# A change to a kernel

A Trainium2 kernel in raw Bass. Each change is traced through the code before it is run; then its result is given, and at the end why.

## The inputs

From the reference program:

~~~python
D_MODEL = 1024
BATCH = 1
SEQ = 512
DEPTH = 2
N_EVEN = (DEPTH + 1) // 2
N_ODD = DEPTH // 2
D_FF = 2816
POOL_WINDOWS = (2, 4, 8, 16)
POOL_GROUPS = len(POOL_WINDOWS)
POOL_DIM = D_MODEL // 2
POOL_GROUP_DIM = POOL_DIM // POOL_GROUPS
MLA_HEADS = 8
QK_NOPE_DIM = D_MODEL // 16
QK_ROPE_DIM = D_MODEL // 32
QK_HEAD_DIM = QK_NOPE_DIM + QK_ROPE_DIM
V_HEAD_DIM = D_MODEL // 16
Q_LORA_RANK = 3 * D_MODEL // 8
KV_LORA_RANK = D_MODEL // 4
ROPE_THETA = 10000.0
Q_BLOCK = 128
MIX_IN_EVEN = POOL_DIM + Q_LORA_RANK + KV_LORA_RANK + QK_ROPE_DIM
MIX_OUT_EVEN = POOL_DIM + MLA_HEADS * V_HEAD_DIM
CONV_DIM = D_MODEL
CONV_WIDTH = 3
NORM_EPS = 1e-6
DEPTH_2 = 1
MIX_WIDTH = D_MODEL
FNET_WIDTH = MIX_WIDTH // 2
FNET_GROUPS = 4
FNET_GROUP_DIM = FNET_WIDTH // FNET_GROUPS
HEAD_DIM = 64
N_Q_HEADS = (MIX_WIDTH - FNET_WIDTH) // HEAD_DIM
N_KV_HEADS = 2
GQA_GROUP = N_Q_HEADS // N_KV_HEADS
ATTN_WIDTH = N_Q_HEADS * HEAD_DIM
KV_WIDTH = N_KV_HEADS * HEAD_DIM
GRID_W = 64
def setup_inputs(seed=0):
    out = dict(first_inputs(seed))
    for name, value in second_inputs(seed + 1).items():
        if name != "x":
            out[name + "_2"] = value
    return out
def setup_inputs(seed=0):
    import zlib
    import numpy as np
    out = dict(_drawn_inputs(seed))
    spreads = {}
    factors = {'a_q_a_norm': 8.0,
     'a_kv_a_norm': 5.697,
     'a_q_head_norm': 8.0,
     'a_k_head_norm': 8.0,
     'ffn1_norm_2': 4.35,
     'mix_norm_2': 3.957,
     'fnet_b_2': 29.45,
     'q_norm_2': 8.0,
     'k_norm_2': 8.0,
     'ffn2_norm_2': 4.732}
    for name, (base, spread) in spreads.items():
        noise = np.random.default_rng([zlib.crc32(name.encode()), seed]).standard_normal(out[name].shape)
        drawn = base * np.exp(spread * noise) if base else spread * noise
        out[name] = __import__('jax').numpy.asarray(drawn.astype(out[name].dtype))
    for name, factor in factors.items():
        out[name] = (out[name] * factor).astype(out[name].dtype)
    return out
~~~

## The kernel

This version passes the check below. Parts that the changes do not touch are left out, as marked.

~~~python
from contextlib import ExitStack
import numpy as np
import concourse.bass as bass
from concourse import mybir
from concourse.alu_op_type import AluOpType as ALU
F = mybir.dt.float32
R = mybir.dt.float32r
ACT = mybir.ActivationFunctionType
AX = mybir.AxisListType.X
T = 512
D = 1024
KT = D // 128
# ... lines 13 to 44 left out
    def wait_ge(self, event, name):
        if name is HERE:
            value = event.n
        elif isinstance(name, int):
            value = name
        elif self.counting:
            value = event.value.get(name, 1)
        else:
            value = event.value[name]
        if value > self.seen.get(event, 0):
            self.seen[event] = value
            self.e.wait_ge(event.sem, value)
class Counting:
    def wait_ge(self, *a, **k):
        return self
# ... lines 60 to 63 left out
def bc(ap, axis, shape):
    return ap.unsqueeze(axis).to_broadcast(shape)
def rows_of(w, k0, k1, n0, n1):
    return w[k0:k1, n0:n1].rearrange("(k p) n -> p k n", p=min(128, k1 - k0))
def chunks(w, k0, k1, n0, n1, per=None):
    n = n1 - n0
    per = per or min(4, CAP // n)
    got = []
    for k in range(k0, k1, per * 128):
        top = min(k1, k + per * 128)
        full, rest = divmod(top - k, 128)
        cut = k + full * 128
        assert rest in (0, 64)
        moves = [(0, (0, n), 0, rows_of(w, k, cut, n0, n1))] if full else []
        if rest:
            moves += [(row, (0, n), full, rows_of(w, cut, top, n0, n1)) for row in (0, 64)]
        got.append((moves, n, full + (rest > 0)))
    return got
def chunks_down(w, f):
    return [c for n0, n1, per in DOWN for c in chunks(w, 0, f, 128 * n0, 128 * n1, per)]
def chunks_ffn(wg, wu, wd, first=False):
    f, got = wg.shape[1], []
    for n0 in range(0, f // 256 * 256, 256):
        n1 = n0 + 256
        if first and n0 == 0:
            got += [c for k0, k1 in FIRST for c in chunks(wg, k0, k1, 0, 256, 4)]
            got += chunks(wu, 0, D, 0, 256, 4)
            continue
        got += chunks(wg, 0, D, n0, n1, 4) + chunks(wu, 0, D, n0, n1, 4)
    if f % 256:
        n0, n1 = f - 192, f - 64
        got += chunks(wg, 0, D, n0, n1, 8) + chunks(wu, 0, D, n0, n1, 8)
        got.append(([(0, (0, 64), 0, rows_of(wg, 0, D, n1, f)), (0, (64, 128), 0, rows_of(wu, 0, D, n1, f))], 128, KT))
    return got + chunks_down(wd, f)
def weight_stream(a):
    got = []
    got += chunks_ffn(a["ffn1_w_gate"][0], a["ffn1_w_up"][0], a["ffn1_w_down"][0], True)
    wi = a["a_w_in"][0]
    for n0, n1 in ((0, 256), (256, 512), (896, 1024), (1024, 1184), (512, 768), (768, 896)):
        got += chunks(wi, 0, D, n0, n1, 8 if n1 - n0 == 128 else 4)
    got += chunks(a["a_w_pool"][0].rearrange("g c d -> (g c) d"), 0, 512, 0, 128)
    for n0 in (0, 512):
        got += chunks(a["a_w_kv_up"][0], 0, 256, n0, n0 + 512)
    got += chunks(a["a_w_q_up"][0], 0, 384, 0, 288)
    got += chunks(a["a_w_out"][0], 0, 512, 0, 256)
    for n0, n1 in ((288, 576), (576, 768)):
        got += chunks(a["a_w_q_up"][0], 0, 384, n0, n1)
    for k0 in (0, 512):
        for n0 in range(256 if k0 == 0 else 0, D, 256):
            got += chunks(a["a_w_out"][0], k0, k0 + 512, n0, n0 + 256)
    for w in ("ffn2", "ffn1"):
        l = 0 if w == "ffn2" else 1
        got += chunks_ffn(a[w + "_w_gate"][l], a[w + "_w_up"][l], a[w + "_w_down"][l])
    for m in range(KT):
        for part in (1, 2, 0):
            n0 = part * D + m * 128
            got += chunks(a["c_w_in"][0], 0, D, n0, n0 + 128, 8)
# ... lines 121 to 128 stand in the diff
    for k0 in (0, 512):
        for n0 in range(0, D, 256):
            got += chunks(a["w_out_2"], k0, k0 + 512, n0, n0 + 256)
    got += chunks_ffn(a["ffn2_w_gate_2"], a["ffn2_w_up_2"], a["ffn2_w_down_2"])
    return got
def build(nc, a, out):
    ctx = ExitStack()
    with ctx:
# ... lines 137 to 139 left out
        def sb(name, shape, dt):
            size = 4 * int(np.prod(shape[1:]))
            at = -(-(place[0] - 128) // 256) * 256 + 128 if size >= 512 else -(-place[0] // 32) * 32
            place[0] = at + size
            return nc.alloc_sbuf_tensor_at(name, shape, dt, offset=at)
        mm, whi, act, wlo, dve, pool = (Event(sem(n)) for n in ("mm", "whi", "act", "wlo", "dve", "pool"))
        raw_in = [Event(sem(f"raw_in{i}")) for i in range(N_RAW)]
        par_in, gain_in, out_in = Event(sem("par_in")), Event(sem("gain_in")), Event(sem("out_in"))
        x_in = [Event(sem(f"x_in{t}")) for t in range(KT)]
        X = sb("X", [128, KT, T], F)
        Xh = sb("Xh", [128, KT, T], R)
        Xl = sb("Xl", [128, KT, T], R)
# ... lines 152 to 156 left out
        gain0 = sb("gain0", [128, KT], F)
# ... lines 158 to 161 left out
        half = sb("half", [128, 32], F)
# ... lines 163 to 170 left out
        banks = [ctx.enter_context(nc.psum_tensor(f"bank{i}", [128, 512], F)) for i in range(8)]
# ... lines 172 to 179 left out
        def part_of(n, bufs):
            _, width, nk = stream[n]
            return bufs[n % N_RAW][:, 0:nk * width]
        def views(n):
            _, width, nk = stream[n]
# ... lines 185 to 221 left out
        gRB = sb("g_RB", [128, 8, T], R)
        gKT = sb("g_KT", [128, 2, 2, T], R)
        gVh, gVl = (sb(n, [128, 4, 2, 2, 64], R) for n in ("g_Vh", "g_Vl"))
        gABh, gABl = (sb(n, [128, 4, 4, 128], R) for n in ("g_ABh", "g_ABl"))
# ... lines 226 to 228 left out
        gqtm = sb("g_qtm", [128, 4, 8, 2, 64], F)
        gktm = sb("g_ktm", [128, 4, 2, 2, 64], F)
        gP6 = [sb(f"g_P{i}", [128, T], F) for i in range(6)]
        gtabs = sb("g_tabs", [128, 4, 4, 64], F)
# ... lines 233 to 235 left out
        gssq, gvq, grq, gsc = (sb(n, [128, 4, 8], F) for n in ("g_ssq", "g_vq", "g_rq", "g_sc"))
# ... lines 237 to 278 left out
        class BankRing:
            def __init__(self, free):
                self.free_banks = list(free)
            def take(self, name, among=range(8)):
                bank_of[name] = next(b for b in self.free_banks if b in among)
                self.free_banks.remove(bank_of[name])
                return bank_of[name]
            def free(self, name):
                self.free_banks.append(bank_of[name])
# ... lines 288 to 294 left out
        def tensor_program(e, w):
# ... lines 296 to 298 left out
            def take(b, name):
                before, held[b] = held.get(b), name
                for event in (act, dve):
                    if ("read", before) in event.value:
                        w.wait_ge(event, ("read", before))
                return banks[b]
# ... lines 305 to 311 left out
            def mm3(o, lh, ll, rh, rl, start, stop, *names):
                e.matmul(o, ll, rh, start=start, stop=False)
                e.matmul(o, lh, rl, start=False, stop=False)
                i = e.matmul(o, lh, rh, start=False, stop=stop)
                if names:
                    i.then_inc(mm.up(*names), 1)
# ... lines 318 to 322 left out
            def proj(outs, widths, kt, hi, lo, ready, hooks, half=False):
                into = [take(*o) for o in outs]
                k = 0
                while k < kt:
                    n, h, l, nk = chunk()
                    for kk in range(nk):
                        last = k + kk == kt - 1
                        ready(k + kk)
                        for m, wd in enumerate(widths):
                            sl = slice(sum(widths[0:m]), sum(widths[0:m + 1]))
                            names = [outs[m][1]] if last else []
                            if kk == nk - 1 and m == len(widths) - 1:
                                names.append(("used", n))
                            if half and last:
                                mm2(into[m][0:wd, :], h[:, kk, sl], l[:, kk, sl], hi[:, k + kk, :], *names)
                            else:
                                mm3(into[m][0:wd, :], h[:, kk, sl], l[:, kk, sl], hi[:, k + kk, :], lo[:, k + kk, :],
                                    k + kk == 0, last, *names)
                    k += nk
                    if hooks:
                        hooks.pop(0)()
            def nothing():
                pass
            def x_ready(s):
                def ready(k):
# ... lines 348 to 371 left out
            def last_tile(s, hi, lo, kt):
# ... lines 373 to 382 left out
                def factors(part):
                    name = ("rb", 10, part)
                    bank = take(LAST[part][2], name)
                    w.wait_ge(dve, ("diag", 10, part))
                    e.matmul(bank[:, 0:256], ones[:, :], fdiag[part][:, :], start=True, stop=True).then_inc(mm.up(name), 1)
                for part, (q0, q1) in enumerate(HALVES):
                    name = ("down", s, 7, part)
                    bank = take(LAST[part][0], name)
                    for k in range(kt):
                        if k == len(rows):
                            _, h, l, nk = chunk()
                            rows += [(h, l, kk) for kk in range(nk)]
                        h, l, kk = rows[k]
# ... lines 396 to 405 left out
            def ffn(s):
# ... lines 407 to 418 left out
                def ready(k):
# ... lines 420 to 430 left out
            def turn(b, name, srcs, rows=128):
                bank = take(b, name)
                for t, src in enumerate(srcs):
                    e.transpose(bank[0:rows, t * 128:(t + 1) * 128], src, ident).then_inc(mm.up(name), 1)
            def first_half(s, t, ks=range(4)):
# ... lines 436 to 438 left out
                sl = slice(128 * (t % 2), 128 * (t % 2) + 128)
# ... lines 440 to 447 left out
            def second_half(s, pair, ks):
# ... lines 449 to 451 left out
                into = []
# ... lines 453 to 456 left out
                for k in ks:
                    w.wait_ge(act, ("ch", s, 4 + k))
                    w.wait_ge(dve, ("cl", s, 4 + k))
                    for i in range(2):
                        sl = slice(128 * i, 128 * i + 128)
# ... lines 462 to 466 left out
            ring = [None]
# ... lines 468 to 551 left out
            def mixer_mla(s):
                hooks = [nothing, *stats(s)]
                ready = x_ready(s)
# ... lines 555 to 575 left out
                def latents(k0, kt, t):
                    sl = slice(t * 128, t * 128 + 128)
# ... lines 578 to 580 left out
                    return [(aRB[:, k, sl], aRB[:, 5 + k, sl]) for k in range(k0, k0 + kt)]
# ... lines 582 to 587 left out
                ring[0] = BankRing((6, 4, 5, 7, 0, 1, 2, 3))
                def queries(g):
                    h0, nh = QGROUPS[g]
                    n, h, l, _ = chunk()
                    for t in range(4):
                        name = ("q", s, g, t)
                        token_major(ring[0].take(name), name, latents(0, 3, t), h, l, nh * 96, n if t == 3 else None)
                        yield
                        ring[0].free(name)
                        yield
                for _ in queries(0):
# ... lines 599 to 601 left out
                def later():
                    yield from queries(1)
                    yield from queries(2)
                def prepare(k):
# ... lines 606 to 617 left out
                    name = (("qt", "kt")[which], s, h)
                    turn(ring[0].take(name), name, [tm[:, t, h, :] for t in range(4)], 96)
                    ring[0].free(name)
                attention(mA, prepare, later())
            def mixer_conv(s):
                hooks = [*stats(s)]
                ready = x_ready(s)
                for m in range(KT):
                    for j, side in enumerate(("gc", "hh", "gb")):
                        proj([((3 * m + j) % 6, (side, s, m))], [128], KT, Xh, Xl, ready, hooks)
                mm.also(("xused", s))
                def ready_y(k):
                    w.wait_ge(act, ("yh", s, k))
                    w.wait_ge(dve, ("yl", s, k))
                residual(s, lambda t: (6 + t) % 8 if t < 6 else t - 2, *Y, KT, ready_y)
# ... lines 633 to 661 stand in the diff
                        if g == 3 and j == 3:
                            last.append(("used", n))
                        mm3(bank[:, sl], gRB[:, g, sl], gRB[:, 4 + g, sl], h[:, 0, c], l[:, 0, c], True, j != 2, *last)
                        if j == 2:
                            mm3(bank[:, sl], gZ[0][:, g, :], gZ[1][:, g, :], h[:, 0, 0:128], l[:, 0, 0:128], False, True)
                mm.also(("chan", s))
                def turn_queries(bank, h):
                    w.wait_ge(dve, ("scaled", s, h))
                    turn(bank, ("qt", s, h), [gqtm[:, t, h].rearrange("p a b -> p (a b)") for t in range(4)])
                def prepare(k):
                    h, which = divmod(k, 4)
                    if which == 0 and 2 <= h < 8:
                        turn_queries(ring[0].take(("qt", s, h)), h)
# ... lines 675 to 684 stand in the diff
                        n, h, l, _ = over[j // 2]
                        names = [("seq", s, g)] if j == 3 else []
                        if g == 3 and j % 2:
                            names.append(("used", n))
# ... lines 689 to 697 stand in the diff
                        name = ("mixed", s, g)
                        bank = take(ring[0].take(name), name)
                        w.wait_ge(act, ("seq", s, g))
                        w.wait_ge(dve, ("seq", s, g))
                        mm3(bank[:, :], h[:, g, :], l[:, g, :], gRB[:, g, :], gRB[:, 4 + g, :], True, True, name,
                            *([("used", n)] if g == 3 else []))
                        yield
                    for g in range(4):
                        ring[0].free(("mixed", s, g))
# ... lines 707 to 711 left out
                    ring[0].free(("half", s, 0))
# ... lines 713 to 717 left out
        def scalar_program(e, w):
# ... lines 719 to 729 left out
            def use(chunks=1):
                for _ in range(chunks):
                    used[0] += 1
                    while split[0] < min(used[0] + AHEAD, len(stream)):
                        high()
            def square(src, dst=None, scale=1.0, view=lambda b: b[:, :]):
                if dst is None:
                    c = squares[0]
                    squares[0] += 1
                    if c >= 2:
                        w.wait_ge(dve, ("summed", c - 2))
                    e.activation(view(sq[c % 2]), src, ACT.Square, scale=scale).then_inc(act.up(("square", c)), 1)
                else:
                    e.activation(dst, src, ACT.Square).then_inc(act.up(), 1)
            def x_square(s, t):
                if t == 0 and s >= 2:
                    w.wait_ge(mm, ("stat", s - 1))
                square(X[:, t, :], acc[s % 2][:, :] if t == 0 else None)
            def x_high(s, t, gain, *free):
# ... lines 749 to 751 left out
                e.activation(Xh[:, t, :], X[:, t, :], ACT.Copy, scale=col(gain, t)).then_inc(act.up(("xh", s, t)), 1)
            def copy(dst, src, *names, scale=1.0):
                e.activation(dst, src, ACT.Copy, scale=scale).then_inc(act.up(*names), 1)
            def factors(s, b=7):
                w.wait_ge(mm, ("rb", s))
                copy(rb[s % 2][:, :], banks[b][:, :], ("rb", s), ("read", ("rb", s)))
# ... lines 758 to 761 left out
            def residual(s, kt, gain):
                for t0, t1, per in DOWN if s < 9 else DOWN[0:-1]:
                    use(-(-kt // per))
# ... lines 765 to 769 left out
            def ffn(s):
                f, gain = FFN[s]
                nt = -(-f // 128)
                for j in range(-(-nt // 2)):
                    if j == 0:
                        use(6 if s == 1 else 3)
                        factors(s)
# ... lines 777 to 780 left out
                    for ht in range(2 * j, min(2 * j + 2, nt)):
# ... lines 782 to 786 left out
                        copy(H[0][0:wd, ht, :], A[0:wd, :], ("hh", s, ht))
                residual(s, nt, gain)
            def attention(m, prepare, fill):
                s = m.s
                def exponentials(k):
                    n, P = m.cols(k), m.P[k % len(m.P)]
                    w.wait_ge(dve, ("nb", s, k))
                    if k >= len(m.P):
# ... lines 795 to 801 stand in the diff
                    if m.causal or k % 4 < 3:
                        return
                    n, P = m.cols(k), m.P[k % len(m.P)]
                    w.wait_ge(dve, ("inv", s, k))
                    w.wait_ge(act, ("exp", s, k))
                    copy(P[:, 0:n], P[:, 0:n], ("weights", s, k), scale=m.Li[:, k:k + 1])
                def turned_high(k):
                    w.wait_ge(mm, ("turn", s, k))
                    w.wait_ge(mm, ("out", s, k // 4 - 1, k % 4 // 2) if k >= 4 else ("ahead", s))
                    copy(turned(m, k)[0], banks[bank_of["turn", s, k]][:, 0:m.cols(k)].rearrange("p (c q) -> p c q", q=128),
                         ("turned", s, k))
                def put(h):
# ... lines 814 to 816 left out
                    copy(Xh[rows, g, :], banks[bank_of["out", s, h]][rows, :], ("ch", s, g), ("ch", s, g, h % 2))
# ... lines 818 to 841 left out
            def mixer_out(s, gain):
                for t in range(4):
                    if t % 2 == 0:
                        use()
                    x_high(s, t, gain, "half", s, 7)
                    x_square(s, t)
                use()
                for t in range(4, KT):
# ... lines 850 to 852 left out
                for t in range(4, KT):
                    x_square(s, t)
            def mixer_mla(s):
# ... lines 856 to 895 left out
                for c in range(2):
                    use()
                    for t in range(4):
# ... lines 899 to 903 left out
                        copy(aktm[:, t, hs, 0:64], v4[:, :, 0:64], ("knope", s, c, t), scale=r1)
                        square(v4[:, :, 0:64], None, r1, lambda b: b[:, 0:256].rearrange("p (h c) -> p h c", h=4))
                        copy(aVh[:, t, vs].rearrange("p (h c) -> p h c", h=4), v4[:, :, 64:128], ("v", s, t), ("vh", s, c, t),
                             scale=r1)
                def queries(g):
                    use()
                    h0, nh = QGROUPS[g]
                    for t in range(4):
                        q4 = banks[bank_of["q", s, g, t]][:, 0:nh * 96].rearrange("p (h c) -> p h c", c=96)
                        w.wait_ge(mm, ("q", s, g, t))
                        w.wait_ge(dve, ("pooled", s, 3))
                        copy(aqtm[:, t, h0:h0 + nh, 0:64], q4[:, :, 0:64], ("q", s, g, t))
                        square(q4, None, 1.0, lambda b: b[:, 0:nh * 96].rearrange("p (h c) -> p h c", c=96))
                        yield
                        yield
                for _ in queries(0):
# ... lines 920 to 922 left out
                def later():
                    yield from queries(1)
                    yield from queries(2)
                def prepare(k):
# ... lines 927 to 929 left out
                    name = ("qt", "kt")[which]
# ... lines 931 to 933 left out
                    if which == 0:
                        copy(buf[0:96, 0, :], banks[bank_of[name, s, h]][0:96, :], ("q", s, h))
                    else:
                        w.wait_ge(dve, ("gcol", s))
                        copy(buf[0:96, 0, :], banks[bank_of[name, s, h]][0:96, :], ("k", s, h), scale=agcol[0:96, 0:1])
                attention(mA, prepare, later())
                mixer_out(s, "ffn2_0")
            def mixer_conv(s):
                begin(s)
                for m in range(KT):
                    if m == 0:
                        use(2)
                        factors(s)
                        use()
                    else:
                        use(3)
                    w.wait_ge(dve, ("y", s, m))
                    copy(Y[0][:, m, :], cy[m % 2][:, :], ("yh", s, m))
                residual(s, KT, "ffn2_1")
# ... lines 953 to 967 stand in the diff
                            w.wait_ge(pool, ("r4", s))
                            r1 = r4[s % 2][:, t:t + 1]
                            square(k2, None, r1, lambda b: b[:, 0:128].rearrange("p (h c) -> p h c", h=2))
# ... lines 971 to 978 stand in the diff
                    for g in (2 * n, 2 * n + 1):
                        w.wait_ge(dve, ("fold", s, g))
                        copy(gRB[:, g, :], gP[g][:, :])
                        copy(gZ[0][:, g, 0:1], gfold[g % 2][:, 256:257], ("u", s, g))
# ... lines 983 to 989 stand in the diff
                    copy(gQS[:, h, :], banks[bank][:, :], ("q", s, h))
                def prepare(k):
                    h, which = divmod(k, 4)
                    if which == 0 and 2 <= h < 8:
# ... lines 994 to 1007 stand in the diff
                w.wait_ge(mm, ("xused", s))
                def later():
                    use()
                    yield
                    for g in range(4):
                        w.wait_ge(mm, ("mixed", s, g))
                        e.activation(Xh[:, g, :], banks[bank_of["mixed", s, g]][:, :], ACT.Identity,
# ... lines 1015 to 1020 left out
            copy(spare[:, :], ones[:, 0:1])
            w.wait_ge(gain_in, 16)
            for t in range(KT):
                w.wait_ge(x_in[t], 16)
                copy(Xh[:, t, :], X[:, t, :], ("xh", 0, t), scale=gain0[:, t:t + 1])
                if t in (0, 1, 2, 4):
                    high()
            for t in range(KT):
# ... lines 1029 to 1032 left out
            copy(identR[:, :], ident)
            w.wait_ge(pool, "ones")
            copy(onesR[:, :], ones[:, :], "ones")
            copy(maskR[:, :], col("mask", 0, 128), "mask")
# ... lines 1037 to 1040 left out
            for part, (q0, q1) in enumerate(HALVES):
                w.wait_ge(dve, ("x", 9, 7, part))
                e.activation(fsq[:, q0:q1], X[:, 7, q0:q1], ACT.Square).then_inc(act.up(("fsq", part)), 1)
        def vector_program(e, w):
# ... lines 1045 to 1056 left out
            def use(chunks=1):
                for _ in range(chunks):
                    used[0] += 1
                    while split[0] < min(used[0] + AHEAD, len(stream)):
                        low()
            def tt(dst, a, b, op, *names):
                e.tensor_tensor(dst, a, b, op).then_inc(dve.up(*names), 1)
# ... lines 1064 to 1070 left out
            def add_square(dst, *names):
                c = sums[0]
                sums[0] += 1
                w.wait_ge(act, ("square", c))
                w.wait_ge(dve, HERE)
                tt(dst[:, :], dst[:, :], sq[c % 2][:, :], ALU.add, ("summed", c), *names)
            def reduce_square(dst, n, c0):
                c = sums[0]
                sums[0] += 1
                w.wait_ge(act, ("square", c))
                e.tensor_reduce(dst, sq[c % 2][:, 0:n].rearrange("p (h c) -> p h c", c=c0), AX, ALU.add).then_inc(
                    dve.up(("summed", c)), 1)
# ... lines 1083 to 1090 left out
            def add_to_x(s, t, bank, product, name):
                w.wait_ge(mm, product)
                tt(X[:, t, :], bank[:, :], X[:, t, :], ALU.add, name, ("read", product))
            def variance(dst, b, n, product, *names):
                w.wait_ge(mm, product)
# ... lines 1096 to 1223 left out
            def mixer_mla(s):
# ... lines 1225 to 1308 left out
                def rotate(src, tc, tsn, n, *names):
                    c = turns[0]
                    turns[0] += 1
                    A, B = ara[c % 2][:, 0:n, :], arb[c % 2][:, 0:n, :]
                    if c >= 2:
                        w.wait_ge(pool, ("rotated", s, c - 2))
                    tt(A, src, tc, ALU.mult)
                    tt(B[:, :, 0:16], src[:, :, 16:32], tsn[:, :, 0:16], ALU.mult)
                    tt(B[:, :, 16:32], src[:, :, 0:16], tsn[:, :, 16:32], ALU.mult, ("rotate", s, c), *names)
# ... lines 1318 to 1353 left out
                def queries(g):
                    use()
                    h0, nh = QGROUPS[g]
                    hs = slice(h0, h0 + nh)
                    for t in range(4):
                        q4 = banks[bank_of["q", s, g, t]][:, 0:nh * 96].rearrange("p (h c) -> p h c", c=96)
                        yield
                        reduce_square(assq[:, t, hs], nh * 96, 96)
                        shape = [128, nh, 32]
                        rotate(q4[:, :, 64:96], bc(atabs[:, 0, t, :], 1, shape), bc(atabs[:, 1, t, :], 1, shape), nh,
                               ("q", s, g, t), ("read", ("q", s, g, t)))
                        if t == 3:
                            w.wait_ge(dve, HERE)
                            tt(avq[:, :, hs], assq[:, :, hs], bc(ar2q[:, :], 2, [128, 4, nh]), ALU.mult)
                            w.wait_ge(dve, HERE)
                            ts(avq[:, :, hs], avq[:, :, hs], 1.0 / 96, EPS, ALU.mult, ALU.add, ("vq", s, g))
                        yield
# ... lines 1371 to 1398 left out
            def mixer_conv(s):
                begin(s)
                r = rb[s % 2][:, :]
                for m in range(KT):
# ... lines 1403 to 1414 left out
                    tt(u[:, 2:], gc, r, ALU.mult, ("read", ("gc", s, m)))
                    w.wait_ge(mm, ("hh", s, m))
                    tt(h[:, :], hh, r, ALU.mult, ("read", ("hh", s, m)))
# ... lines 1418 to 1426 left out
                    tt(g[:, :], gb, r, ALU.mult, ("read", ("gb", s, m)))
# ... lines 1428 to 1432 left out
                residual(s, lambda t: (6 + t) % 8 if t < 6 else t - 2, KT, 1.0, "ffn2_1")
            def mixer_fnet(s):
                begin(s)
                cos, sin = (col(n, 0, 256).rearrange("p (t c) -> p t c", t=4) for n in ("cos2", "sin2"))
                for n, g in ((0, "gq2"), (2, "gk2")):
                    tt(gtabs[:, n], cos, bc(col(g, 0, 64), 1, [128, 4, 64]), ALU.mult)
                    for o in (0, 16, 32, 48):
                        tt(gtabs[:, n + 1, :, o:o + 16], sin[:, :, o:o + 16], bc(col(g, o ^ 16, 16), 1, [128, 4, 16]),
                           ALU.mult, ("tabs", s))
                turns = [0]
                def rotate(src, tc, tsn, n, *names):
                    c = turns[0]
                    turns[0] += 1
                    A, B = (b[c % 2][:, 0:n * 64].rearrange("p (h c) -> p h c", c=64) for b in (gra, grb))
                    w.wait_ge(dve, ("tabs", s))
                    if c >= 2:
                        w.wait_ge(pool, ("rotated", s, c - 2))
                    tt(A, src, tc, ALU.mult)
                    B4, s4, t4 = (v.rearrange("p h (r c) -> p h r c", r=2) for v in (B, src, tsn))
                    for o, p in ((0, 16), (16, 0)):
                        tt(B4[:, :, :, o:o + 16], s4[:, :, :, p:p + 16], t4[:, :, :, o:o + 16], ALU.mult,
                           ("rotate", s, c), *names)
# ... lines 1455 to 1465 stand in the diff
                            w.wait_ge(act, ("v", s, t))
                            for d in range(2):
                                stt(gVl[:, t, :, d, :], v2, r1[:, t:t + 1], gVh[:, t, :, d, :].bitcast(F), ALU.mult,
                                    ALU.subtract, ("v", s, t))
                            shape = [128, 2, 64]
# ... lines 1471 to 1480 stand in the diff
                        w.wait_ge(pool, ("rk", s))
                        tt(grk[:, :, :], grk[:, :, :], bc(r1[:, :], 2, [128, 4, 2]), ALU.mult, ("rk", s))
                tt(gr2[:, :], r1[:, :], r1[:, :], ALU.mult)
                w.wait_ge(dve, HERE)
                tt(gvq[:, :, :], gssq[:, :, :], bc(gr2[:, :], 2, [128, 4, 8]), ALU.mult)
# ... lines 1486 to 1488 left out
                def minus(dst, src, hi, act_name, product, *names):
                    w.wait_ge(act, act_name)
                    tt(dst, src, hi.bitcast(F), ALU.subtract, ("read", product), *names)
                w.wait_ge(act, ("rb", s))
                def fold(g):
                    Z, half, r = gfold[g % 2], gP[g][:, :], rb[s % 2]
                    w.wait_ge(mm, ("u", s, g))
                    w.wait_ge(pool, ("keys", s))
# ... lines 1497 to 1504 stand in the diff
                def folded_low(g):
                    w.wait_ge(act, ("u", s, g))
                    w.wait_ge(dve, ("fold", s, g))
                    w.wait_ge(pool, ("zeros", s))
                    tt(gRB[:, 4 + g, :], gP[g][:, :], gRB[:, g, :].bitcast(F), ALU.subtract)
                    tt(gZ[1][:, g, 0:1], gfold[g % 2][:, 256:257], gZ[0][:, g, 0:1].bitcast(F), ALU.subtract, ("u", s, g))
                def queries(bank, h):
                    minus(gQS[64:128, h, :], banks[bank][64:128, :], gQS[64:128, h, :], ("q", s, h), ("qt", s, h), ("q", s, h))
                def prepare(k):
                    h, which = divmod(k, 4)
                    if which == 0 and 2 <= h < 8:
                        queries(bank_of["qt", s, h], h)
                for n in range(2):
                    use(2)
                    for g in (2 * n, 2 * n + 1):
                        fold(g)
                    for g in (2 * n, 2 * n + 1):
                        folded_low(g)
# ... lines 1523 to 1529 stand in the diff
                tt(gsc[:, :, :], grq[:, :, :], bc(gr8[:, :], 2, [128, 4, 8]), ALU.mult, ("sc", s))
# ... lines 1531 to 1550 stand in the diff
                weighed_low(2)
                weighed_low(3)
                use()
                def later():
# ... lines 1555 to 1557 left out
                    for g in range(4):
                        w.wait_ge(act, ("ch", s, g))
                        stt(Xl[:, g, :], banks[bank_of["mixed", s, g]][:, :], col("fb", g), Xh[:, g, :].bitcast(F), ALU.add,
                            ALU.subtract, ("cl", s, g), ("read", ("mixed", s, g)))
# ... lines 1562 to 1565 left out
                    add_to_x(s, 0, banks[bank_of["half", s, 0]], ("half", s, 0), ("x1", s, 0))
# ... lines 1567 to 1569 left out
            for t in range(KT):
                w.wait_ge(x_in[t], 16)
                w.wait_ge(act, ("xh", 0, t))
                stt(Xl[:, t, :], X[:, t, :], gain0[:, t:t + 1], Xh[:, t, :].bitcast(F), ALU.mult, ALU.subtract,
# ... lines 1574 to 1576 left out
            for t in range(KT):
# ... lines 1578 to 1587 left out
            def last_norm(part):
                w.wait_ge(mm, ("stat", 10, part))
                ts(small[part][:, 0:2], banks[LAST[part][1]][:, 0:2], 1.0 / D, EPS, ALU.mult, ALU.add, ("var", 10, part))
                w.wait_ge(pool, ("r4", 10, part))
                tt(fdiag[part][:, :].rearrange("p (t q) -> p t q", t=2), bc(ident, 1, [128, 2, 128]),
                   bc(r4[part][:, 0:2], 2, [128, 2, 128]), ALU.mult, ("diag", 10, part))
# ... lines 1594 to 1608 left out
        def gpsimd_program(e, w):
            pool.n = 0
            def tt(dst, a, b, op, *names):
                e.tensor_tensor(dst, a, b, op).then_inc(pool.up(*names), 1)
# ... lines 1613 to 1615 left out
            def inverse_root(dst, src, shape, name, source):
# ... lines 1617 to 1621 left out
                w.wait_ge(pool, "half")
# ... lines 1623 to 1640 left out
            def mixer_mla(s):
# ... lines 1642 to 1647 left out
                def rotate(dst, n, *names):
                    c = turns[0]
                    turns[0] += 1
                    w.wait_ge(dve, ("rotate", s, c))
                    tt(dst, ara[c % 2][:, 0:n, :], arb[c % 2][:, 0:n, :], ALU.add, ("rotated", s, c), *names)
                rotate(akrr[:, :, :], 4, ("krr", s))
                def finish_keys(c, t):
                    hs = slice(4 * c, 4 * c + 4)
                    w.wait_ge(pool, ("rk", s, c))
                    tt(aktm[:, t, hs, 64:96], bc(akrr[:, t, :], 1, [128, 4, 32]), bc(ark[:, t, hs], 2, [128, 4, 32]),
# ... lines 1658 to 1666 left out
                def queries(g):
                    h0, nh = QGROUPS[g]
                    hs = slice(h0, h0 + nh)
                    for t in range(4):
                        yield
                        w.wait_ge(act, ("pooled", s, 3))
                        w.wait_ge(dve, ("pooled", s, 3))
                        rotate(aqtm[:, t, hs, 64:96], nh, ("q", s, g, t))
                        if t == 3:
                            inverse_root(arq[:, :, hs], avq[:, :, hs], [4, nh], ("rq", s, g), ("vq", s, g))
                        yield
                for _ in queries(0):
                    pass
                def later():
                    yield from queries(1)
                    for t in range(4):
                        finish_keys(1, t)
                    yield from queries(2)
# ... lines 1685 to 1690 left out
            def mixer_fnet(s):
# ... lines 1692 to 1696 left out
                def rotate(dst, n, *names):
                    c = turns[0]
                    turns[0] += 1
                    A, B = (b[c % 2][:, 0:n * 64].rearrange("p (h c) -> p h c", c=64) for b in (gra, grb))
                    w.wait_ge(dve, ("rotate", s, c))
# ... lines 1702 to 1713 stand in the diff
                        w.wait_ge(pool, HERE)
                        for d in range(2):
                            for t in range(4):
                                tt(gktm[:, t, :, d, :], gkrr[:, t], bc(grk[:, t, :], 2, [128, 2, 64]), ALU.mult,
# ... lines 1718 to 1721 left out
            e.memset(half[:, :], -0.5).then_inc(pool.up("half"), 1)
# ... lines 1723 to 1727 left out
        def sync_program(e, w):
            for event in (*raw_in, *x_in, par_in, gain_in, out_in):
                event.n = 0
            def fetch(n):
# ... lines 1732 to 1734 left out
                moves, width, nk = stream[n]
                r = n % N_RAW
                for row, (c0, c1), k0, src in moves:
                    dst = raw[r][row:row + src.shape[0], 0:nk * width].rearrange("p (k n) -> p k n", n=width)
                    e.dma_start(dst[:, k0:k0 + src.shape[1], c0:c1], src).then_inc(raw_in[r].sem, 16)
# ... lines 1740 to 1743 left out
            e.dma_start(gain0[:, :], a["par"][:, 0:KT]).then_inc(gain_in.sem, 16)
# ... lines 1745 to 1752 left out
            for t in range(5, KT):
# ... lines 1754 to 1758 left out
            for part, (q0, q1) in enumerate(HALVES):
                for t in range(0, KT, 2):
# ... lines 1761 to 1763 left out
            w.wait_ge(out_in, 16 * KT)
# ... lines 1765 to 1852 left out
~~~

## The check

Each version is built for the chip and then run in the instruction-level simulator with its race detector on. The run must end, and the outputs must be finite and agree with the reference within bounds. A version can fail by a data race, a semaphore race, a deadlock, NaN or inf, wrong values, a read of memory that it has not written, or a refusal by the build. The simulator fills memory that was never written with NaN and refuses most reads of bytes that still belong to an earlier tile.

## Change 1, to the kernel above

~~~diff
--- before.py
+++ after.py
@@ -121,8 +121,8 @@
     got += chunks_down(a["c_w_out"][0], D)
     got += chunks_ffn(a["ffn2_w_gate"][1], a["ffn2_w_up"][1], a["ffn2_w_down"][1])
     got += chunks_ffn(a["ffn1_w_gate_2"], a["ffn1_w_up_2"], a["ffn1_w_down_2"])
-    for n0 in (1024, 512, 768, 0, 256):
-        got += chunks(a["w_in_2"], 0, D, n0, n0 + 256, 4)
+    for n0, n1 in ((1024, 1280), (512, 1024), (0, 256), (256, 512)):
+        got += chunks(a["w_in_2"], 0, D, n0, n1)
     got += chunks(a["dft_c"], 0, 128, 0, 256)
     got += chunks(a["dft_t"], 0, T, 0, T)
     got += chunks(a["fnet_w_2"].rearrange("g c d -> (g c) d"), 0, 512, 0, 128)
@@ -633,29 +633,33 @@
             def mixer_fnet(s):
                 hooks = [nothing, *stats(s, 3, 4)]
                 ready = x_ready(s)
-                for blk in range(3):
-                    into = [take(4 * (1 - blk % 2) + t, ("tok", s, blk, t)) for t in range(4)]
-                    for kc in range(2):
+                for blk, width in enumerate((256, 512)):
+                    into = [4 * (1 - blk) + t for t in range(4)]
+                    k0 = 0
+                    while k0 < KT:
                         n, h, l, nk = chunk()
                         for t in range(4):
                             sl = slice(t * 128, t * 128 + 128)
+                            if k0 == 0:
+                                into[t] = take(into[t], ("tok", s, blk, t))
                             for k in range(nk):
-                                kk = 4 * kc + k
+                                kk = k0 + k
                                 ready(kk)
                                 last = kk == KT - 1
-                                mm3(into[t][:, 0:256], Xh[:, kk, sl], Xl[:, kk, sl], h[:, k, :], l[:, k, :], kk == 0,
+                                mm3(into[t][:, 0:width], Xh[:, kk, sl], Xl[:, kk, sl], h[:, k, :], l[:, k, :], kk == 0,
                                     last, *([("tok", s, blk, t)] if last else []),
                                     *([("used", n)] if k == nk - 1 and t == 3 else []))
+                        k0 += nk
                         if hooks:
                             hooks.pop(0)()
                 for n in range(2):
-                    proj([(2 * n + m, ("u", s, 2 * n + m)) for m in range(2)], [128, 128], KT, Xh, Xl, ready, None)
+                    proj([(4 + 2 * n + m, ("u", s, 2 * n + m)) for m in range(2)], [128, 128], KT, Xh, Xl, ready, None)
                 mm.also(("xused", s))
                 n, h, l, _ = chunk()
                 for g in range(4):
                     w.wait_ge(act, ("u", s, g))
                     w.wait_ge(dve, ("u", s, g))
-                    bank = take(4 + g, ("chan", s, g))
+                    bank = take(g, ("chan", s, g))
                     for j in range(4):
                         sl, c = slice(128 * j, 128 * j + 128), slice(128 * (j // 2), 128 * (j // 2) + 128)
                         last = [("chan", s, g)] if j == 3 else []
@@ -675,10 +679,10 @@
                         ring[0].free(("qt", s, h))
                 w.wait_ge(pool, ("keys", s))
                 for p in range(2):
-                    turn(p, ("kt", s, p), [gktm[:, t, p].rearrange("p a b -> p (a b)") for t in range(4)])
+                    turn(4 + p, ("kt", s, p), [gktm[:, t, p].rearrange("p a b -> p (a b)") for t in range(4)])
                 over = [chunk() for _ in range(2)]
                 for g in range(4):
-                    bank = take(4 + g, ("seq", s, g))
+                    bank = take(g, ("seq", s, g))
                     w.wait_ge(act, ("chan", s, g))
                     w.wait_ge(dve, ("chan", s, g))
                     for j in range(4):
@@ -689,9 +693,9 @@
                         mm3(bank[:, :], gABh[:, g, j, :], gABl[:, g, j, :], h[:, j % 2, :], l[:, j % 2, :], j == 0, j == 3,
                             *names)
                     if g == 0:
-                        turn_queries(2, 0)
-                        turn_queries(3, 1)
-                ring[0] = BankRing((2, 3, 0, 1, 4, 5, 6, 7))
+                        turn_queries(6, 0)
+                        turn_queries(7, 1)
+                ring[0] = BankRing((6, 7, 4, 5, 0, 1, 2, 3))
                 def later():
                     n, h, l, _ = chunk()
                     for g in range(4):
@@ -795,7 +799,7 @@
                         w.wait_ge(mm, ("turn", s, k - len(m.P)))
                     elif not m.causal:
                         w.wait_ge(mm, ("kt", s, 1))
-                        w.wait_ge(pool, ("tok", s, 2, 3))
+                        w.wait_ge(pool, ("tok", s, 1, 3))
                     e.activation(P[:, 0:n], banks[bank_of["score", s, k]][:, 0:n], ACT.Exp, **exp_args(m, k),
                                  accum_out=m.L[:, k:k + 1]).then_inc(act.up(("exp", s, k), ("read", ("score", s, k))), 1)
                 def normalise(k):
@@ -953,15 +957,13 @@
             def mixer_fnet(s):
                 begin(s)
                 use(2)
-                for blk in range(3):
+                for blk in range(2):
                     if blk == 1:
                         use()
-                        factors(s, 4)
-                        use()
-                    elif blk == 2:
-                        use(2)
+                        factors(s, 7)
+                        use(3)
                     for t in range(4):
-                        bank = banks[4 * (1 - blk % 2) + t]
+                        bank = banks[4 * (1 - blk) + t]
                         w.wait_ge(mm, ("tok", s, blk, t))
                         if blk == 0:
                             k2, v2 = (bank[:, o:o + 128].rearrange("p (h c) -> p h c", h=2) for o in (0, 128))
@@ -971,8 +973,7 @@
                             for d in range(2):
                                 copy(gVh[:, t, :, d, :], v2, ("v", s, t), scale=r1)
                         else:
-                            square(bank[:, 0:256].rearrange("p (h c) -> p h c", h=4), None, 1.0,
-                                   lambda b: b[:, 0:256].rearrange("p (h c) -> p h c", h=4))
+                            square(bank[:, :])
                 w.wait_ge(pool, ("zeros", s))
                 for n in range(2):
                     use(2)
@@ -983,7 +984,7 @@
                 use()
                 for g in range(4):
                     w.wait_ge(mm, ("chan", s, g))
-                    copy(gABh[:, g, :, :], banks[4 + g][:, :].rearrange("p (j c) -> p j c", j=4), ("chan", s, g))
+                    copy(gABh[:, g, :, :], banks[g][:, :].rearrange("p (j c) -> p j c", j=4), ("chan", s, g))
                 use()
                 def queries(bank, h):
                     w.wait_ge(mm, ("qt", s, h))
@@ -994,14 +995,14 @@
                         queries(bank_of["qt", s, h], h)
                 def weighed(g):
                     w.wait_ge(mm, ("seq", s, g))
-                    copy(gRB[:, g, :], banks[4 + g][:, :], ("seq", s, g))
+                    copy(gRB[:, g, :], banks[g][:, :], ("seq", s, g))
                 for p in range(2):
                     w.wait_ge(mm, ("kt", s, p))
-                    copy(gKT[:, 0, p, :], banks[p][:, :], *[("k", s, h) for h in range(4 * p, 4 * p + 4)])
+                    copy(gKT[:, 0, p, :], banks[4 + p][:, :], *[("k", s, h) for h in range(4 * p, 4 * p + 4)])
                 w.wait_ge(mm, ("chan", s))
                 weighed(0)
-                queries(2, 0)
-                queries(3, 1)
+                queries(6, 0)
+                queries(7, 1)
                 for g in range(1, 4):
                     weighed(g)
                 use()
@@ -1455,11 +1456,11 @@
                 r1 = r4[s % 2]
                 use(2)
                 norm(s, 3)
-                for blk in range(3):
+                for blk in range(2):
                     if blk:
-                        use(2)
+                        use(4)
                     for t in range(4):
-                        bank, product = banks[4 * (1 - blk % 2) + t], ("tok", s, blk, t)
+                        bank, product = banks[4 * (1 - blk) + t], ("tok", s, blk, t)
                         if blk == 0:
                             k2, v2 = (bank[:, o:o + 128].rearrange("p (h c) -> p h c", h=2) for o in (0, 128))
                             reduce_square(gssk[:, t, :], 128, 64)
@@ -1471,10 +1472,12 @@
                             rotate(k2, bc(gtabs[:, 2, t, :], 1, shape), bc(gtabs[:, 3, t, :], 1, shape), 2,
                                    ("read", product))
                         else:
-                            reduce_square(gssq[:, t, 4 * blk - 4:4 * blk], 256, 64)
+                            reduce_square(gssq[:, t, :], 512, 64)
                             shape = [128, 4, 64]
-                            rotate(bank[:, 0:256].rearrange("p (h c) -> p h c", h=4), bc(gtabs[:, 0, t, :], 1, shape),
-                                   bc(gtabs[:, 1, t, :], 1, shape), 4, ("read", product))
+                            for half in range(2):
+                                rotate(bank[:, 256 * half:256 * half + 256].rearrange("p (h c) -> p h c", h=4),
+                                       bc(gtabs[:, 0, t, :], 1, shape), bc(gtabs[:, 1, t, :], 1, shape), 4,
+                                       ("read", product))
                     if blk == 0:
                         w.wait_ge(dve, HERE)
                         ts(gvk[:, :, :], gssk[:, :, :], 1.0 / 64, EPS, ALU.mult, ALU.add, ("vk", s))
@@ -1497,8 +1500,8 @@
                     if g >= 2:
                         w.wait_ge(act, ("u", s, g - 2))
                         w.wait_ge(dve, ("u", s, g - 2))
-                    tt(Z[:, 0:T], banks[g][:, :], r[:, :], ALU.mult)
-                    tt(Z[:, T:T + 1], banks[g][:, 0:1], r[:, 0:1], ALU.mult, ("read", ("u", s, g)))
+                    tt(Z[:, 0:T], banks[4 + g][:, :], r[:, :], ALU.mult)
+                    tt(Z[:, T:T + 1], banks[4 + g][:, 0:1], r[:, 0:1], ALU.mult, ("read", ("u", s, g)))
                     w.wait_ge(dve, HERE)
                     tt(half[:, 0:256], Z[:, 0:256], Z[:, 512:256:-1], ALU.add)
                     tt(half[:, 256:512], Z[:, 0:256], Z[:, 512:256:-1], ALU.subtract, ("fold", s, g))
@@ -1523,7 +1526,7 @@
                 use()
                 for g in range(4):
                     name = ("chan", s, g)
-                    minus(gABl[:, g, :, :], banks[4 + g][:, :].rearrange("p (j c) -> p j c", j=4), gABh[:, g, :, :], name, name,
+                    minus(gABl[:, g, :, :], banks[g][:, :].rearrange("p (j c) -> p j c", j=4), gABh[:, g, :, :], name, name,
                           name)
                 use()
                 w.wait_ge(pool, ("rq", s))
@@ -1531,20 +1534,20 @@
                 def scale(*heads):
                     for h in heads:
                         q = gqtm[:, :, h].rearrange("p t a b -> p t (a b)")
-                        w.wait_ge(pool, ("tok", s, 1 + h // 4, 3))
+                        w.wait_ge(pool, ("tok", s, h // 4, 3))
                         w.wait_ge(dve, ("sc", s))
                         tt(q, q, bc(gsc[:, :, h], 2, [128, 4, 128]), ALU.mult, ("scaled", s, h))
                 def weighed_low(g):
                     name = ("seq", s, g)
-                    minus(gRB[:, 4 + g, :], banks[4 + g][:, :], gRB[:, g, :], name, name, name)
+                    minus(gRB[:, 4 + g, :], banks[g][:, :], gRB[:, g, :], name, name, name)
                 scale(0, 1)
                 for p in range(2):
-                    minus(gKT[:, 1, p, :], banks[p][:, :], gKT[:, 0, p, :], ("k", s, 4 * p), ("kt", s, p),
+                    minus(gKT[:, 1, p, :], banks[4 + p][:, :], gKT[:, 0, p, :], ("k", s, 4 * p), ("kt", s, p),
                           *[("k", s, h) for h in range(4 * p, 4 * p + 4)])
                 scale(2, 3)
                 weighed_low(0)
-                queries(2, 0)
-                queries(3, 1)
+                queries(6, 0)
+                queries(7, 1)
                 scale(4, 5)
                 weighed_low(1)
                 scale(6, 7)
@@ -1702,12 +1705,13 @@
                     if len(dst.shape) == 4:
                         A, B = (bc(v, 2, [128, n, 2, 64]) for v in (A, B))
                     tt(dst, A, B, ALU.add, ("rotated", s, c), *names)
-                for blk in range(3):
+                for blk in range(2):
                     for t in range(4):
                         if blk == 0:
                             rotate(gkrr[:, t], 2)
                         else:
-                            rotate(gqtm[:, t, 4 * blk - 4:4 * blk], 4, ("tok", s, blk, t))
+                            for half in range(2):
+                                rotate(gqtm[:, t, 4 * half:4 * half + 4], 4, ("tok", s, half, t))
                     if blk == 0:
                         inverse_root(grk[:, :, :], gvk[:, :, :], [4, 2], ("rk", s), ("vk", s))
                         w.wait_ge(dve, ("rk", s))
~~~

### Trace

1. The hunks in order.
 - Stream: `w_in_2` is cut as 256, 512, 256, 256 columns, with the default `per`.
 - Tensor program: token-major blocks become widths 256 and 512, the take of each bank moves into the `t` loop, "u" goes to banks 4 to 7, "chan" to 0 to 3.
 - Tensor program, later: "kt" to banks 4 and 5, "seq" to 0 to 3, the first queries to 6 and 7, and a new ring order.
 - `exponentials`: the pool wait becomes `("tok", s, 1, 3)`.
 - Scalar: two blocks, `factors(s, 7)` for `factors(s, 4)`, `use(3)`, a 512-wide square, bank renumbering.
 - Vector: two blocks, `use(4)`, a 512-wide reduction, two rotates per `t`, `fold` from `4 + g`, renumbering, `("tok", s, h // 4, 3)`.
 - Pool: two rotates per `t`, named by `half`.

2. Are the chunk counts still matched? `CAP` is left out, but `over = [chunk() for _ in range(2)]` serves the 512-column `dft_t` with four k-tiles, so `CAP // 512` is 2. Width 256 gives `per` 4 if `CAP` is at least 1024, which that quotient implies. The new list yields 2 + 4 + 2 + 2 = 10 chunks; the old one yielded 5 × 2 = 10. Scalar calls `use(2)`, `use()`, `use(3)`, six before the u loop, as 2 + 1 + 1 + 2 was. Vector calls 2 + 4 = 6. The buffers hold 1024 columns either way. This closes.

3. The tensor loop. Block 0 has `into = [4, 5, 6, 7]`, chunks 0 and 1, nk = 4. Block 1 has `[0, 1, 2, 3]`, chunks 2 to 5, nk = 2: k0 = 0, 2, 4, 6, last at kk = 7. Each bank number is replaced by a tensor only at k0 == 0 and used afterwards. The `if hooks` line is reached after chunks 0 to 5, six times as before. `names` for "used" fall on k == nk - 1 and t == 3. A 512-column fp32 output is 2 KiB, one bank, which the Trainium skill gives as the limit for one matmul output. Closed.

4. `factors` against the hook that feeds it. The tensor program keeps `hooks = [nothing, *stats(s, 3, 4)]` as an unchanged context line, and `stats` lies in lines that the diff does not touch. The scalar side is `copy(rb[s % 2][:, :], banks[b][:, :], ("rb", s), ("read", ("rb", s)))` after `w.wait_ge(mm, ("rb", s))`. Which bank does the broadcast product go to? The kernel before the change passes and reads it with `factors(s, 4)`, so `stats(s, 3, 4)` puts it in bank 4; the 3 agrees with vector's `norm(s, 3)`. Neither the call nor the function changes, so the product still lands in bank 4. The new scalar code reads bank 7.

5. What does bank 7 hold then? Block 0 has `4 * (1 - 0) + 3` = 7, so bank 7 columns 0 to 255 are the raw key and value products of tokens 384 to 511, and columns 256 to 511 are left from an earlier product. The next writer of bank 7 is `take(4 + 2 * n + m, ...)` with n = 1, m = 1, that is ("u", s, 3), after block 1. So the copy fills `rb[s % 2]` with token-major k/v numbers where the per-token factor, broadcast over partitions, should be.

6. Could that read be a race first? The wait on `("rb", s)` comes after the block-0 matmuls into bank 7 in program order, and the Trainium skill's TensorEngine page says matmuls complete in program order, so the write is ordered. The later write of bank 7 follows `take(4, ("u", s, 0))`, whose previous holder is ("rb", s), and that take waits on scalar's ("read", ("rb", s)). Ordered too. Vector's rotate for t = 3 also reads bank 7, and no printed wait orders it with this copy; both are reads, so no bytes conflict, though the Trainium skill's PSUM page counts two engines reading one bank at once as a collision. In time, the copy waits for a whole further chunk of matmuls and the rb product, so an overlap is possible but not likely.

7. Who uses `rb`? `fold` does: `tt(Z[:, 0:T], banks[4 + g][:, :], r[:, :], ALU.mult)` with `r = rb[s % 2]`. Every u column is scaled by a k/v product instead of 1/rms, and `half`, `gRB`, "chan", "seq" and "mixed" follow into `Xh`. The numbers are finite, since old PSUM contents there are results of earlier matmuls. The Fourier half of the mixer is wrong by a whole factor, differing per partition and token.

8. The remaining places. Rotations: vector makes 4 + 8 = 12 turns, pool takes 12 in the same order (t, then half), so `("rotated", s, c - 2)` matches. `scale` for h = 0 waits ("tok", s, 0, 3), for h = 7 waits ("tok", s, 1, 3); pool gives both names. `reduce_square(gssq[:, t, :], 512, 64)` gives 8 values for a width of 8, and `square(bank[:, :])` fills the 512 columns of `sq`.

9. Banks afterwards. `fold` reads 4 + g, as "u" writes. "chan" takes g after ("read", ("tok", s, 1, g)), recorded last by the second rotate, and scalar's square is waited for by `reduce_square` before it. "kt" takes 4 + p after ("u", s, p) is read; queries take 6 and 7 likewise. `minus` and `weighed` read the matching numbers. The ring starts at 6, 7, 4, 5, the same roles as 2, 3, 0, 1. These agree.

10. Weighing. No cycle appears: `factors` waits for a hook after a chunk already split by `use()`. The certain fault on every schedule is the broadcast factor written to bank 4 and copied from bank 7. A read-read bank overlap in step 6 is only possible. The forecast is finite output that disagrees with the reference.

Verdict before the run: it gives wrong values (chance of passing: 4 in 100).

### Result

The version failed with a data race.

~~~text
PsumBankConflict: PSUM bank conflict (core 0): Activation READ(bank7) and the earlier DVE READ(bank7) both use PSUM bank 7, partitions 0-31, and nothing orders them: the earlier instruction is DVE instruction #1468 and engine Activation is only synchronized with DVE instructions through #1454.
Prior Instruction I-21872 : DVE TensorScalarPtr out=[dt.float32r@g_Vl_147_set+832:[[1024, 128], [128, 2], [1, 64]]] in=[dt.float32@bank7_set+128:[[512, 128], [1, 128]], dt.float32@r40_80_set+3:[[4, 128], [1, 1]], dt.float32@g_Vh_146_set+832:[[1024, 128], [128, 2], [1, 64]]] op0=AluOpType.mult reverse0=False op1=AluOpType.subtract reverse1=False apply_transpose=False is_tensor_scalar_addr=False is_scalar_tensor_tensor=True is_tensor_tensor_scan=False negate_second_output=False  update:S[dve]++1
Current Instruction I-18031 : ACT Activation wait:S[mm]>=803 out=[dt.float32@rb0_69_set:[[512, 128], [1, 512]]] in=[dt.float32@bank7_set:[[512, 128], [1, 512]], 0, 1, 0] func=ActivationFunctionType.Copy  update:S[act]++1
~~~

## Trying a fix

Step 4 found the fault and step 6 the overlap: ACT I-18031 is the `factors(s, 7)` copy into rb0, and DVE I-21872 (#1468, beyond #1454) is the `gVl` subtraction for t = 3. Reading bank 4 restores the reader that matches the unchanged `stats(s, 3, 4)`.

~~~diff
--- before.py
+++ after.py
@@ -961,5 +961,5 @@
                     if blk == 1:
                         use()
-                        factors(s, 7)
+                        factors(s, 4)
                         use(3)
                     for t in range(4):
~~~

The broadcast's take of bank 4 waits until vector has read `("tok", s, 0, 0)`, and `("u", s, 0)` takes bank 4 only after `("read", ("rb", s))`, so the copy is ordered against both neighbours. The hook's chunk index and the three chunks used before `factors` match the passing kernel. What remains is a fault hidden behind this one, in the left-out attention and residual bank choices or in the larger `use(3)` and `use(4)` look-ahead; the printed renumbering is consistent, so that weighs little. Chance of passing: 86 in 100.

The patched version passed the check.

The pass confirms that reading bank 4 ends the conflict and gives values within bounds; the patched version was not run on a chip. The patch cures the fault and gives up only the change's move of that read to bank 7. The forecast rested on left-out lines where it said that the broadcast's take waits for `("tok", s, 0, 0)`. Passing 7 to `stats` instead is untested.

## Why change 1 failed

The deciding rule, from the message and the Trainium skill's PSUM page, is that two engines may not use one bank and quadrant at the same time, reads included. Before the change the copy read the bank that the broadcast product was written to. Likely that product follows a `take(4, ...)` that waits for the earlier readers of bank 4, so the wait on `("rb", s)` covered them; the hook's lines are left out.

A chip would be harmed: by the PSUM page a read-read overlap in one bank and quadrant raises an error and mostly returns wrong data when the accesses coincide, and the wrong factor is there in any case.

The trace in hindsight. Step 6 went wrong. It found the right two engines and bank, though it named vector's rotate for t = 3 where the message names the `stt` that comes just before it. It wrote "no printed wait orders it with this copy; both are reads, so no bytes conflict", then set the pair aside because "an overlap is possible but not likely". The check asks whether anything orders the accesses, not how probable the overlap is.

The printed `factors` waits on `("rb", s)` alone, and in block 0 scalar's bank-7 work comes before vector's `stt`, so no printed wait makes scalar follow it. The call that takes bank 4 for the broadcast product is left out. By the printed `take` it would wait for vector's work through the read of `("tok", s, 0, 0)`, which comes before the `stt` for t = 3. That was reason to put the bank conflict first in the forecast, though the left-out lines of `stats` could have held another wait. Step 10 ranked it as only possible and put wrong values first, though the race stops the run before any output is compared.

Steps 4 and 5, the wrong bank for the factor, hold on the code, but no run reached that result. Step 7 goes too far where it says that every u column is scaled by a k/v product: by step 5 only columns 0 to 255 of bank 7 hold those products, and the other columns are left from an earlier product. Step 6's argument that the matmul write is ordered stands. The wrong factor is absent from the patched version, which calls `factors(s, 4)`.

To carry over. When a change renumbers the PSUM bank an engine reads, list every other engine's access to that bank in the same 32-partition quadrants, reads too, and find what orders each pair; an unordered pair is a failure of this check however far apart the two seem in time.
